# A change to a kernel

A Trainium2 kernel in raw Bass. Each change is traced through the code before it is run; then its result is given, and at the end why.

## The inputs

From the reference program:

~~~python
D_MODEL = 1024
BATCH = 1
SEQ = 256
DEPTH = 1
D_MIX = D_MODEL
CONV_WIDTH = D_MIX // 2
CONV_GROUPS = 8
CONV_K = 3
GLA_WIDTH = D_MIX - CONV_WIDTH
GLA_HEADS = 4
GLA_DV = GLA_WIDTH // GLA_HEADS
GLA_DK = GLA_DV // 2
GLA_RANK = 16
GLA_NORMALIZER = 16.0
GLA_CHUNK = 64
N_EXPERTS = 32
TOP_K = 4
D_FF = D_MODEL
SWIGLU_LIMIT = 7.0
SWIGLU_ALPHA = 1.702
MOE_BLOCK = 256
RMS_EPS = 1e-5
D_IN = 3 * CONV_WIDTH + 2 * GLA_HEADS * GLA_DK + 2 * GLA_WIDTH + GLA_RANK
kernel_name = "hybrid_conv_gla_moe_block"
_drawn_inputs = setup_inputs
def setup_inputs(seed: int = 0) -> dict:
    key = jax.random.key(seed)
    ks = jax.random.split(key, 17)
    f32 = jnp.float32
    def nrm(k, shape, scale):
        return jax.random.normal(k, shape, f32) * scale
    return {
        "x": nrm(ks[0], (BATCH, SEQ, D_MODEL), 1.0),
        "norm_mix_g": 1.0 + nrm(ks[1], (DEPTH, D_MODEL), 0.02),
        "w_in": nrm(ks[2], (DEPTH, D_MODEL, D_IN), D_MODEL ** -0.5),
        "conv_w": nrm(ks[3], (DEPTH, CONV_K, CONV_WIDTH), CONV_K ** -0.5),
        "w_gk_up": nrm(ks[4], (DEPTH, GLA_RANK, GLA_HEADS * GLA_DK), GLA_RANK ** -0.5),
        "b_gk_up": nrm(ks[5], (DEPTH, GLA_HEADS * GLA_DK), 0.1),
        "gla_norm_g": 1.0 + nrm(ks[6], (DEPTH, GLA_DV), 0.02),
        "w_out": nrm(ks[7], (DEPTH, D_MIX, D_MODEL), D_MIX ** -0.5),
        "norm_ffn_g": 1.0 + nrm(ks[8], (DEPTH, D_MODEL), 0.02),
        "w_router": nrm(ks[9], (DEPTH, D_MODEL, N_EXPERTS), D_MODEL ** -0.5),
        "b_router": nrm(ks[10], (DEPTH, N_EXPERTS), 0.01),
        "w_gate_up": nrm(ks[11], (DEPTH, N_EXPERTS, D_MODEL, 2 * D_FF), D_MODEL ** -0.5),
        "b_gate_up": nrm(ks[12], (DEPTH, N_EXPERTS, 2 * D_FF), 0.02),
        "w_down": nrm(ks[13], (DEPTH, N_EXPERTS, D_FF, D_MODEL), D_FF ** -0.5),
        "b_down": nrm(ks[14], (DEPTH, N_EXPERTS, D_MODEL), 0.02),
        "norm_final_g": 1.0 + nrm(ks[15], (D_MODEL,), 0.02),
    }
def setup_inputs(seed=0):
    import zlib
    import numpy as np
    out = dict(_drawn_inputs(seed))
    spreads = {}
    factors = {'gla_norm_g': 3.248,
     'b_router': 2.917,
     'b_gate_up': 6.225,
     'b_down': 7.204,
     'norm_final_g': 2.868}
    for name, (base, spread) in spreads.items():
        noise = np.random.default_rng([zlib.crc32(name.encode()), seed]).standard_normal(out[name].shape)
        drawn = base * np.exp(spread * noise) if base else spread * noise
        out[name] = jnp.asarray(drawn.astype(out[name].dtype))
    for name, factor in factors.items():
        out[name] = (out[name] * factor).astype(out[name].dtype)
    return out
~~~

## The kernel

This version passes the check below. Parts that the changes do not touch are left out, as marked.

~~~python
import numpy as np
import concourse.bass as bass
from concourse import mybir
from contextlib import ExitStack
P = 128
D = 1024
T = 256
TT = T // P
KT = D // P
CONV = 512
CT = CONV // P
TAPS = 3
HEADS = 4
DK = 64
DV = 128
PAIRS = HEADS // 2
CH = 64
NCH = T // CH
RANK = 16
QUAD = 32
# ... lines 21 to 28 left out
BLOCKS = T // SLOTS
EXTRA = T * TOP // SLOTS
# ... lines 31 to 33 left out
COL_BGK, COL_GLA, COL_CONV, COL_FFN = 0, 2, 3, 3 + TAPS * CT
# ... lines 35 to 108 left out
def build(nc, x, x_cols, cols_in, w_qk, w_in, w_gk_down, w_gk_up, w_out, w_router, b_router, w_expert, b_gate_up, w_down_last, b_down, norm_final_g, out):
# ... lines 110 to 119 left out
    with ctx:
        def sem(name):
            return ctx.enter_context(nc.semaphore(name))
# ... lines 123 to 138 left out
        y_t = at("y_t", [P, KT, T], 8192)
# ... lines 140 to 145 left out
        (p_t, bdn, gates_t, bias_t, ident, ones, before, slot1, gates, rank1, chosen, table,
         cols, ss, ss3, rest, root, var, lnv, rstd, tmp2, eps_c, one_c, n_items, cnt, more, block_c, boff_c, exp_c, place, extra1,
         hot, n_f, lmax, four, ngt, ssh, minus_half) = row((
             ("p_t", [P, T], f32), ("bdn", [P, HALF], f32), ("gates_t", [P, TT, P], f32),
             ("bias_t", [P, 2, F // P, E], f32), ("ident", [P, P], f32),
             ("ones", [P, P], f32), ("before", [P, P], f32), ("slot1", [P, P], f32), ("gates", [P, TT, E], f32),
# ... lines 152 to 154 left out
             ("eps_c", [P, 1], f32), ("one_c", [P, 1], f32), ("n_items", [1, 2], i32), ("cnt", [E, 1], f32),
# ... lines 156 to 166 left out
        gk, la, lb, e_neg, e_rem, k_rem, reset, wgk, gkl = row((
            ("gk", [P, PAIRS, T], f32), ("la", [P, PAIRS, T], f32), ("lb", [P, PAIRS, T], f32),
            ("e_neg", [P, PAIRS, T], f32), ("e_rem", [P, PAIRS, T], f32), ("k_rem", [P, PAIRS, T], f32),
            ("reset", [P, PAIRS * NCH, CH], f32), ("wgk", [P, KT, QUAD], f32), ("gkl", [P, T], f32)),
            slot_at(6), slot_end(6))
        qk, k_dec, q_dec, e_pos, k_row, wgu = row((
            ("qk", [P, 2, PAIRS, T], f32), ("k_dec", [P, PAIRS, 2, T], f32), ("q_dec", [P, PAIRS, T], f32),
            ("e_pos", [P, PAIRS, T], f32), ("k_row", [P, TT, PAIRS * P], f32), ("wgu", [P, PAIRS, P], f32)),
            slot_at(7), slot_end(7))
        h_sums = at("h_sums", [P, 4, 4, P], slot_at(6))
        parts_of = at("parts_of", [P, PARTS, 2, P], slot_at(6) + 8192)
        w_sum = at("w_sum", [P, 4, 2 * P], slot_at(6) + 12288)
        v_row, state, sc = row((
            ("v_row", [P, TT, HEADS * DV], f32), ("state", [P, NCH - 1, PAIRS, 2, DV], f32),
            ("sc", [P, TT, HEADS, P], f32)), slot_at(8), slot_end(8))
        g_t, sil, conv, u_t = row((
            ("g_t", [P, HEADS, T], f32), ("sil", [P, HEADS, T], f32), ("conv", [P, CT, T], f32),
# ... lines 184 to 189 stand in the diff
            ("g_h", [P, GPAD + KT * T], f32), ("u_pad", [P, CT, T + TAPS - 1], f32), ("wr", [P, KT, E], f32),
            ("wr_g", [P, KT, E], f32), ("bc", [P, T], f32), ("parts_sb", [P, P], f32),
            ("ident4", [P, E], f32)), slot_at(10), slot_end(10))
        y_sums = at("y_sums", [P, 2, 4, P], slot_at(10) + 4 * (GPAD + KT * T))
        g_mix = g_h[:, 0:KT]
        h_t = g_h[:, GPAD:GPAD + KT * T].rearrange("p (k t) -> p k t", k=KT)
        y_out = at("y_out", [P, TT, D], slot_at(SPARE[0]))
        g_bc = at("g_bc", [P, D], slot_at(SPARE[0]) + 8192)
        slot1x = at("slot1x", [P, BLOCKS, P], slot_at(SPARE[0]) + 12288)
        act_last = at("act_last", [P, F // P, SLOTS], slot_at(SPARE[0]) + 14336)
        x_t_last = at("x_t_last", [P, KT, SLOTS], slot_at(SPARE[1]))
        p_t_last = at("p_t_last", [P, T], slot_at(SPARE[1]) + 2048)
        def act_of(it):
            return act_last if isinstance(it, int) and it == E - 1 else act
        def x_t_of(it):
# ... lines 205 to 207 left out
        bank = [ctx.enter_context(nc.psum_tensor(f"bank{i}", [P, 512], f32)) for i in range(4)]
# ... lines 209 to 231 left out
        s_ol = sem("o_log_ready")
# ... lines 233 to 248 left out
        s_part = sem("block_product_kept")
        s_quad = sem("quadrant_ready")
        s_gk = sem("gk_ready")
        s_gkb = sem("gk_biased")
        s_ln = sem("softplus_ready")
        s_cs = sem("log_sums_ready")
        s_ex = sem("decays_ready")
        s_dec = sem("decayed_ready")
        s_kt = sem("k_transposed")
        s_krow = sem("k_row_ready")
        s_kv = sem("kv_ready")
        s_st = sem("state_ready")
        s_sc = sem("scores_ready")
        s_sck = sem("scores_kept")
        s_mask = sem("scores_masked")
        s_o = sem("o_ready")
# ... lines 265 to 270 stand in the diff
        s_ys = sem("y_sum_ready")
        s_wsum = sem("out_weight_sum_ready")
        s_xo = sem("out_product_added")
        s_op = sem("out_projected")
        s_x2 = sem("x2_ready")
        s_parts = sem("partial_logits_ready")
        s_partk = sem("partial_logits_kept")
        s_id4 = sem("stacked_identity_ready")
        s_lg = sem("logits_ready")
        s_lgk = sem("logits_less_max")
        s_le = sem("logits_exp")
        s_cho = sem("chosen_ready")
        s_rk = sem("ranked")
        s_cnt = sem("counted")
        s_more = sem("more_ready")
# ... lines 286 to 316 left out
        s_zl = sem("last_z_half_ready")
        s_yl = sem("last_half_added")
        s_gb = sem("g_final_broadcast")
        s_gbk = sem("g_final_ready")
        s_xg2 = sem("x3_times_g")
        s_sq = sem("x3_squared")
        s_xgx = sem("x3_times_g_again")
        s_sqx = sem("x3_squared_again")
        s_tot = sem("x3_mean_square_ready")
        s_pow = sem("x3_rstd_ready")
        s_fin = sem("out_ready_dve")
        s_fin1 = sem("out_ready_act")
        s_slot1x = sem("slot_table_ready")
        s_out = sem("out_stored")
        s_dve = sem("dve_step")
# ... lines 332 to 337 stand in the diff
        def chunk_view(c, k):
            return ring[mix_slot(c)][:, :].rearrange("p (k n) -> p k n", k=k)
        def w_block(c, m, half):
            return chunk_view(BLOCKED[c], KT)[:, 4 * half:4 * half + 4, 2 * P * m:2 * P * (m + 1)]
        def h_block(half, t):
            return h_t[:, 4 * half:4 * half + 4, t * P:(t + 1) * P]
        def out_block(m, half):
            k = slice(0, CT) if half else slice(CT, KT)
            return ring[mix_slot(WO)][:, :].rearrange("p (q k c) -> p q k c", q=2, k=KT)[:, m, k, :]
        def y_block(half, t):
            k = slice(0, CT) if half else slice(CT, KT)
            return y_t[:, k, t * P:(t + 1) * P]
        def quad_of(x, m, t):
            return x[:, 2 * m:2 * m + 2, t * P:(t + 1) * P]
        out_a, out_b, out_c, out_d = (bank[i][:, 0:2 * P] for i in (5, 6, 7, 4))
# ... lines 353 to 357 left out
        def _(sp):
            for i, (k0, k1) in enumerate(FIRST_KS):
                c = slice(GPAD + k0 * T if i else 0, GPAD + k1 * T)
# ... lines 361 to 366 left out
            for c in range(1, MIX_CHUNKS):
# ... lines 368 to 372 left out
                if c == VV:
                    h = slice(0, CHUNK // 2)
                    sp.dma_start(ring[mix_slot(VV)][:, h], src[:, h]).then_inc(s_v0, 16)
                    h = slice(CHUNK // 2, CHUNK)
# ... lines 377 to 379 left out
            def load(it, j, e, c=slice(0, CHUNK)):
                at_c = slice(j % 2 * CHUNK + c.start, j % 2 * CHUNK + c.stop)
# ... lines 382 to 392 left out
                                         w_expert[ds(first + odd, 1), i].rearrange("e p n -> p (e n)")).then_inc(
                                             s_slot[signal_slot(InLoop(first, odd), 2 * i)], 16)
            for g in [0, 1, 2, 6, 7, 3, 4, 5] + list(range(8, len(LOAD_ORDER))):
                it, j = LOAD_ORDER[g]
                if it in PAIRED:
                    if g == LOOP_FROM * ITEM_CHUNKS:
                        load_loop()
                    continue
                if g > 0:
                    if g < 5:
                        sp.wait_ge(s_prod, PRODUCTS * g)
                    elif g == 5:
                        sp.wait_ge(s_quad, QUADS * len(BLOCKED))
                    elif g == 6:
                        sp.wait_ge(s_o, 2)
# ... lines 408 to 414 stand in the diff
                    elif g == 10:
                        sp.wait_ge(s_op, 2)
                    elif g == 11:
                        sp.wait_ge(s_lg, 2)
                    elif g not in IN_PARTS:
                        sp.wait_ge(s_used, g - RING + 1)
                    if g in IN_PARTS:
                        parts = IN_PARTS[g]
                        for p in range(parts):
                            if g == 10:
                                if p == 1:
                                    sp.wait_ge(s_op, 3)
                            elif p == parts - 1:
                                sp.wait_ge(s_used, g - RING + 1)
                            elif g == RING:
# ... lines 430 to 432 left out
                            load(it, j, it, slice(p * CHUNK // parts, (p + 1) * CHUNK // parts))
                    elif (it, j) in PIECES:
                        ends = PIECES[it, j]
                        for p in range(len(ends) - 1):
                            c = slice(ends[p], ends[p + 1])
                            at_c = slice(j % 2 * CHUNK + ends[p], j % 2 * CHUNK + ends[p + 1])
# ... lines 439 to 463 left out
        def _(pool):
            steps = [0]
            def link(ins):
                steps[0] += 1
                ins.then_inc(s_pool, 1)
                pool.wait_ge(s_pool, steps[0])
            pool.memset(ones[:, :], 1.0).then_inc(s_ones, 1)
# ... lines 471 to 474 left out
            link(pool.memset(eps_c[:, :], EPS))
# ... lines 476 to 482 left out
            link(pool.affine_select(out=before[:, :], in_=ones[:, :], compare_op=ALU.is_gt, fill=0.0,
# ... lines 484 to 498 left out
            for t in range(TT):
                pool.affine_select(out=sc[:, t, :, :], in_=sc[:, t, :, :], compare_op=ALU.is_ge, fill=0.0,
                                   base=0, pattern=[[0, HEADS], [1, P]], channel_multiplier=-1).then_inc(s_mask, 1)
# ... lines 502 to 505 left out
            for t in range(TT):
                c = slice(t, t + 1)
# ... lines 508 to 510 left out
        def _(act_e):
            act_e.preload_act_table_set("natural_log_exp_and_others")
            for i, (k0, k1) in enumerate(FIRST_KS):
                c = slice(k0 * HALF, k1 * HALF)
# ... lines 515 to 521 left out
            def rsqrt(t, total, plus):
                roots[0] += 1
                c = slice(t, t + 1)
                act_e.activation(lnv[:, c], total, ACT.Ln, scale=1.0 / D, bias=plus).then_inc(s_lv, 1)
                act_e.wait_ge(s_lv, roots[0])
                act_e.activation(root[:, c], lnv[:, c], ACT.Exp, scale=-0.5).then_inc(s_rs, 1)
# ... lines 528 to 530 left out
            square_sum(1, y_t[:, 0:4, :].rearrange("p k t -> p (k t)"))
            for t in range(TT):
                act_e.wait_ge(s_ss, t + 1)
                rsqrt(t, ss[:, t:t + 1], eps_c[:, 0:1])
# ... lines 535 to 537 left out
            for i in range(SPLITS):
                c = slice(i % 2 * HALF, (i % 2 + 1) * HALF)
                act_e.dma_start(bdn[i * E:(i + 1) * E, :], b_down[0][:, c]).then_inc(s_bias, 16)
            def keep_v(n):
                i = PROJ[n][1]
                act_e.wait_ge(s_pj, n + 1)
                act_e.activation(v_row[:, i, :], bank[n % 4][:, :], ACT.Copy, scale=rstd[:, i:i + 1]).then_inc(s_pk, 1)
# ... lines 545 to 547 left out
            act_e.activation(lb[:, :, :], la[:, :, :], ACT.Exp, scale=-1.0).then_inc(s_sp, 1)
            act_e.wait_ge(s_sp, 2)
            act_e.activation(la[:, :, :], lb[:, :, :], ACT.Ln, bias=one_c[:, 0:1]).then_inc(s_ln, 1)
            keep_v(3)
            act_e.wait_ge(s_cs, 1)
            act_e.activation(e_pos[:, :, :], lb[:, :, :], ACT.Exp, scale=1.0 / NORMALIZER).then_inc(s_ex, 1)
            act_e.activation(e_neg[:, :, :], lb[:, :, :], ACT.Exp, scale=-1.0 / NORMALIZER).then_inc(s_ex, 1)
            act_e.activation(e_rem[:, :, :], gk[:, :, :], ACT.Exp, scale=1.0 / NORMALIZER).then_inc(s_ex, 1)
# ... lines 556 to 558 left out
                act_e.copy(parts_of[:, p, :, :], src).then_inc(s_part, 1)
            def keep_parts(c):
                act_e.wait_ge(s_quad, QUADS * c)
                keep_part(c, 0, 1, acc_a)
                keep_part(c, 1, 3, acc_c)
                keep_part(c, 2, 4, acc_d)
                keep_part(c, 3, 5, acc_a)
            keep_parts(0)
            act_e.preload_act_table_set("sigmoid_and_others")
            act_e.wait_ge(s_quad, QUADS)
            act_e.activation(sil[:, :, :], g_t[:, :, :], ACT.Sigmoid).then_inc(s_sg, 1)
            act_e.preload_act_table_set("natural_log_exp_and_others")
            keep_parts(1)
            for i in range(2):
                act_e.wait_ge(s_o, i + 1)
# ... lines 574 to 586 stand in the diff
                c0 = k0 % 4 * P
                act_e.copy(h_t[:, k0:k1, t * P:(t + 1) * P],
                           dst_bank[:, c0:c0 + (k1 - k0) * P].rearrange("p (a t) -> p a t", t=P)).then_inc(s_trA, 1)
            def square_part(i, c0, c1, junk):
                act_e.activation(junk, xs[:, 1, c0:c1], ACT.Square, accum_out=ss3[:, i:i + 1]).then_inc(s_ss, 1)
            keep_x2(0, 0, 0, 4, bank[0])
            keep_x2(1, 1, 0, 4, bank[5])
            act_e.wait_ge(s_xo, 9)
            square_part(0, 0, 512, h_t[:, 4:8, P:T])
            act_e.wait_ge(s_x2, 1)
            square_sum(0, out_sum[:, :, :].rearrange("p k n -> p (k n)"))
            act_e.wait_ge(s_ss, TT + 2)
            rsqrt(0, ss[:, 0:1], eps_c[:, 0:1])
            keep_x2(2, 0, 4, 8, bank[3])
            act_e.wait_ge(s_parts, 1)
# ... lines 602 to 611 left out
            act_e.activation(ex[:, :, :], ex[:, :, :], ACT.Exp).then_inc(s_le, 1)
# ... lines 613 to 619 left out
            def keep_p_t(it):
                act_e.wait_ge(s_pt, it + 1)
                act_e.copy(p_t_of(it)[:, :], bank[3][:, 0:T]).then_inc(s_ptk, 1)
# ... lines 623 to 625 left out
            def sigmoid(it, h):
                act_e.wait_ge(s_gl, it * 2 + (h + 1))
                act_e.activation(act_of(it)[:, 4 * h:4 * h + 4, :], gu_b[:, 0, :, :], ACT.Sigmoid, scale=ALPHA).then_inc(s_sig, 1)
# ... lines 629 to 656 left out
            def squares(h, t, done, junk):
                c = slice(h * QUARTER, (h + 1) * QUARTER)
# ... lines 659 to 694 left out
            def scale(t, c0, c1):
                act_e.activation(y_out[:, t, c0:c1], y_out[:, t, c0:c1], ACT.Copy, scale=rstd[:, t:t + 1]).then_inc(s_fin1, 1)
            act_e.wait_ge(s_xg2, 3)
            act_e.wait_ge(s_pow, 1)
            scale(0, 0, HALF)
            act_e.wait_ge(s_pow, 2)
            scale(1, 0, QUARTER)
            scale(1, HALF, HALF + QUARTER)
        @block.vector
        def _(dve):
            steps = [0]
            def link(ins):
                steps[0] += 1
                ins.then_inc(s_dve, 1)
                dve.wait_ge(s_dve, steps[0])
            made = [0]
            def rstd_of(t, total, plus):
                c = slice(t, t + 1)
                dve.tensor_scalar(var[:, c], total, -0.5 / D, plus, ALU.mult, ALU.add).then_inc(s_rstd, 1)
                dve.wait_ge(s_rs, made[0] // 3 + 1)
                dve.wait_ge(s_rstd, made[0] + 1)
                dve.scalar_tensor_tensor(out=tmp2[:, c], in0=root[:, c], scalar=root[:, c], in1=var[:, c],
                                         op0=ALU.mult, op1=ALU.mult).then_inc(s_rstd, 1)
                dve.wait_ge(s_rstd, made[0] + 2)
                dve.scalar_tensor_tensor(out=rstd[:, c], in0=tmp2[:, c], scalar=1.5, in1=root[:, c],
                                         op0=ALU.add, op1=ALU.mult).then_inc(s_rstd, 1)
                dve.wait_ge(s_rstd, made[0] + 3)
                made[0] += 3
            for i, (k0, k1) in enumerate(FIRST_KS):
                dve.wait_ge(s_xc[i], 16)
                for k in range(k0, k1):
                    dve.tensor_scalar(h_t[:, k, :], h_t[:, k, :], g_mix[:, k:k + 1], None, ALU.mult).then_inc(s_h, 1)
            dve.wait_ge(s_cols, 16)
            dve.wait_ge(s_const, 1)
            for t in range(TT):
                dve.wait_ge(s_ss, t + 1)
                rstd_of(t, ss[:, t:t + 1], -0.5 * EPS)
                dve.tensor_scalar(diag[:, t, :], ident[:, :], rstd[:, t:t + 1], None, ALU.mult).then_inc(s_diag, 1)
            dve.wait_ge(s_bc, 1)
            dve.tensor_copy(bc[:, :], bank[7][:, 0:T]).then_inc(s_bck, 1)
            dve.wait_ge(s_bck, 1)
            def twice(row):
                return row[:, :].rearrange("p (a t) -> p a t", a=1).broadcast_to([P, 2, T])
            def keep_scaled(n):
                what, i = PROJ[n]
                dve.wait_ge(s_pj, n + 1)
                if what == "gk":
                    dve.tensor_tensor(gkl[:, :], bank[n % 4][:, 0:T], bc[:, :], ALU.mult).then_inc(s_pkd, 1)
                    return
                dve.tensor_tensor(qk[:, i, :, :], two_tiles(n), twice(bc), ALU.mult).then_inc(s_pkd, 1)
            def scale_h(t):
                dve.wait_ge(s_pj, PROJ.index((VV, t)) + 1)
                c = slice(t * P, (t + 1) * P)
                dve.tensor_tensor(h_t[:, :, c], h_t[:, :, c], bc[:, c].rearrange("p (k t) -> p k t", k=1).broadcast_to([P, KT, P]),
                                  ALU.mult).then_inc(s_hs, 1)
# ... lines 750 to 756 left out
            def sum_2(c):
                dve.wait_ge(s_sum, SUMS * c + 1)
                dve.wait_ge(s_prod, PRODUCTS * c + 1)
                dve.tensor_tensor(w_block(c, 0, 0), w_sum[:, :, :], w_block(c, 0, 0), ALU.subtract).then_inc(s_sum, 1)
            def sum_4(c):
                dve.wait_ge(s_sum, SUMS * c + 3)
                dve.wait_ge(s_prod, PRODUCTS * c + 2)
                dve.tensor_tensor(w_block(c, 0, 1), w_block(c, 0, 1), w_block(c, 0, 0), ALU.subtract).then_inc(s_sum, 1)
            def quadrant(c, m, t, product, src, part):
                dst = quad_of((g_t, u_t, u_pad[:, :, TAPS - 1:], y_t)[c], m, t)
                dve.wait_ge(s_prod, PRODUCTS * c + product)
                ins = dve.tensor_tensor(dst, src, parts_of[:, part, :, :], ALU.add)
                if BLOCKED[c] in (CC, BB):
                    link(ins)
                    ins = dve.tensor_tensor(dst, dst, quad_of(u_t if BLOCKED[c] == CC else conv, m, t), ALU.mult)
# ... lines 772 to 788 left out
            for a in range(PAIRS):
                ins = dve.tensor_scalar(gk[:, a, :], bank[4][:, a * T:(a + 1) * T], cols[:, a:a + 1], None, ALU.add)
# ... lines 791 to 796 left out
            link(dve.tensor_tensor_scan(out=lb[:, :, :].rearrange("p a t -> p (a t)"),
                                        data0=reset[:, :, :].rearrange("p a t -> p (a t)"),
                                        data1=la[:, :, :].rearrange("p a t -> p (a t)"),
                                        initial=0.0, op0=ALU.mult, op1=ALU.add))
# ... lines 801 to 806 left out
            dve.scalar_tensor_tensor(out=q_dec[:, :, :], in0=qk[:, 0, :, :], scalar=DK ** -0.5, in1=e_pos[:, :, :],
                                     op0=ALU.mult, op1=ALU.mult).then_inc(s_dec, 1)
            dve.wait_ge(s_ex, 2)
            dve.tensor_tensor(k_dec[:, :, 0, :], qk[:, 1, :, :], e_neg[:, :, :], ALU.mult).then_inc(s_dec, 1)
            dve.wait_ge(s_ex, 3)
            dve.tensor_tensor(k_rem[:, :, :], qk[:, 1, :, :], e_rem[:, :, :], ALU.mult).then_inc(s_dec, 1)
# ... lines 813 to 819 left out
            sum_2(0)
# ... lines 821 to 824 left out
            sum_4(0)
# ... lines 826 to 833 left out
            def keep_scores(b):
                dve.wait_ge(s_sc, b + 1)
                src = bank[5 + b][:, :].rearrange("p (a t c) -> p t a c", a=PAIRS, t=TT)
                for c in range(2):
                    r = slice(CH * c, CH * (c + 1))
                    dve.tensor_copy(sc[r, :, b:HEADS:2, r], src[r, :, :, r]).then_inc(s_sck, 1)
            for n in range(NCH - 1):
                dve.wait_ge(s_kv, n + 1)
                kv = bank[(6, 7, 4)[n]][:, :].rearrange("p (a b v) -> p a b v", a=PAIRS, b=2)
                for b in range(2):
                    r = slice(DK * b, DK * (b + 1))
                    if n == 0:
                        ins = dve.tensor_copy(state[r, 0, :, b, :], kv[r, :, b, :])
                    else:
                        for a in range(PAIRS):
                            last = (n + 1) * CH - 1
                            ins = dve.scalar_tensor_tensor(out=state[r, n, a, b, :], in0=state[r, n - 1, a, b, :],
                                                           scalar=e_pos[r, a, last:last + 1], in1=kv[r, a, b, :],
                                                           op0=ALU.mult, op1=ALU.add)
# ... lines 853 to 856 left out
            sum_2(1)
            sum_4(1)
# ... lines 859 to 862 left out
            dve.scalar_tensor_tensor(out=sil[:, :, :], in0=sil[:, :, :], scalar=cols[:, COL_GLA:COL_GLA + 1], in1=g_t[:, :, :],
                                     op0=ALU.mult, op1=ALU.mult).then_inc(s_sil, 1)
# ... lines 865 to 868 left out
            def convolve(i):
                for j in range(TAPS):
                    for c in range(2 * i, 2 * i + 2):
                        w = cols[:, COL_CONV + j * CT + c:COL_CONV + j * CT + c + 1]
                        src = u_pad[:, c, j:j + T]
                        if j == 0:
                            ins = dve.tensor_scalar(conv[:, c, :], src, w, None, ALU.mult)
                        else:
                            ins = dve.scalar_tensor_tensor(out=conv[:, c, :], in0=src, scalar=w, in1=conv[:, c, :],
                                                           op0=ALU.mult, op1=ALU.add)
                    link(ins)
            dve.wait_ge(s_late, 16 * 2)
            dve.tensor_tensor(wr_g[:, :, :], wr[:, :, :],
                              cols[:, COL_FFN:COL_FFN + KT].rearrange("p (k a) -> p k a", a=1).broadcast_to([P, KT, E]),
                              ALU.mult).then_inc(s_wr, 1)
            dve.tensor_reduce(ident4[:, :], ident[:, :].rearrange("p (c e) -> p e c", c=SPLITS), AX.X, ALU.add).then_inc(s_id4, 1)
            dve.wait_ge(s_slot[mix_slot(WO)], 16)
            dve.tensor_tensor(out_sum[:, :, :], out_block(1, 0), out_block(1, 1), ALU.add).then_inc(s_wsum, 1)
            dve.tensor_tensor(out_block(1, 0), out_block(0, 0), out_block(1, 0), ALU.subtract).then_inc(s_wsum, 1)
            sum_2(2)
            sum_4(2)
            dve.wait_ge(s_quad, 2 * QUADS)
            quad_11(2)
            sum_1(3)
            sum_3(3)
            quad_22(2)
            quad_21(2)
            dve.wait_ge(s_quad, 2 * QUADS + 3)
            convolve(1)
# ... lines 898 to 914 stand in the diff
            quad_21(3)
            quad_12(3)
            LAST_BLOCK = PRODUCTS * len(BLOCKED)
            dve.wait_ge(s_quad, QUADS * len(BLOCKED))
            dve.tensor_tensor(h_block(0, 1), y_block(1, 1), y_block(0, 1), ALU.subtract).then_inc(s_ys, 1)
            dve.wait_ge(s_ys, 1)
            dve.tensor_tensor(y_sums[:, 1, :, :], y_block(1, 1), y_sums[:, 0, :, :], ALU.subtract).then_inc(s_ys, 1)
            dve.wait_ge(s_ys, 3)
            dve.wait_ge(s_prod, LAST_BLOCK)
            dve.tensor_tensor(h_block(1, 1), y_block(1, 0), y_sums[:, 1, :, :], ALU.subtract).then_inc(s_ys, 1)
            def add_product(m, t, src):
                c = slice(2 * P * m, 2 * P * (m + 1))
                dve.tensor_tensor(xs[:, t, c], xs[:, t, c], src, ALU.add).then_inc(s_xo, 1)
            dve.wait_ge(s_prod, LAST_BLOCK + 1)
            add_product(0, 0, out_a)
# ... lines 930 to 955 left out
            def choose(t):
                link(dve.scalar_tensor_tensor(out=lg[:, t, :], in0=bank[4][:, t * E:(t + 1) * E], scalar=rstd[:, t:t + 1],
                                              in1=br_bc[:, :], op0=ALU.mult, op1=ALU.add))
# ... lines 959 to 962 left out
            def rank_and_place(t):
                dve.wait_ge(s_rk, t + 1)
                link(dve.scalar_tensor_tensor(out=rank1[:, t, :], in0=bank[5][:, t * E:(t + 1) * E], scalar=1.0,
                                              in1=chosen[:, t, :], op0=ALU.add, op1=ALU.mult))
                dve.tensor_scalar(p_row[:, t, :], slot1[:, 0:SLOTS], rank1[:, t, 0:1], rstd[:, t:t + 1],
                                  ALU.is_equal, ALU.mult).then_inc(s_p0, 1)
# ... lines 969 to 979 left out
            link(dve.tensor_scalar(rest[:, 0:1], rest[:, 1:2], 1.0 / D, EPS, ALU.mult, ALU.add))
            dve.tensor_scalar(rest[:, 1:2], rest[:, 0:1], -0.5, None, ALU.mult).then_inc(s_rest, 1)
# ... lines 982 to 984 left out
            dve.tensor_copy(h_t[:, 6:8, P:T], bank[6][:, 2 * P:4 * P].rearrange("p (a t) -> p a t", a=2)).then_inc(s_trD, 1)
# ... lines 986 to 993 left out
            link(dve.tensor_tensor(ex[:, :, :], ex[:, :, :], chosen[:, :, :], ALU.mult))
            link(dve.tensor_reduce(ngt[:, :], ex[:, :, :], AX.X, ALU.add))
            link(dve.reciprocal(ngt[:, :], ngt[:, :]))
            dve.tensor_tensor(gates[:, :, :], ex[:, :, :],
                              ngt[:, :].rearrange("p (t a) -> p t a", a=1).broadcast_to([P, TT, E]), ALU.mult).then_inc(s_gtk, 1)
            dve.wait_ge(s_gtk, 1)
            def place_rows(e, slots):
                for t in range(TT):
                    dve.tensor_scalar(p_row[:, t, :], slots, rank1[:, t, ds(e, 1)], rstd[:, t:t + 1],
                                      ALU.is_equal, ALU.mult)
            def place_gates(e, slots2):
                for t in range(TT):
                    ins = dve.tensor_scalar(p_gate[:, t, :], slots2, rank1[:, t, ds(e, 1)],
                                            gates[:, t, ds(e, 1)], ALU.is_equal, ALU.mult)
                ins.then_inc(s_p, 1)
            def keep_turned(it):
                dve.wait_ge(s_xT, it + 1)
                g = cols[:, COL_FFN:COL_FFN + KT].rearrange("p (a f s) -> p a f s", a=2, s=1)
                dve.tensor_tensor(x_t_of(it)[:, :, :].rearrange("p (a f) s -> p a f s", a=2),
                                  bank[3][:, :].rearrange("p (f a s) -> p a f s", f=4, a=2),
                                  g.broadcast_to([P, 2, 4, SLOTS]), ALU.mult).then_inc(s_xt, 1)
            dve.tensor_copy(gates4[:, :, :, :], gates[:, :, :].rearrange("p t (a e) -> p t a e", a=1)
                            .broadcast_to([P, TT, SPLITS, E])).then_inc(s_gtk, 1)
            for i in range(2):
                dve.wait_ge((s_xT_a, s_xT)[i], 1)
                f = slice(2 * i, 2 * i + 2)
                dve.tensor_tensor(x_t[:, :, :].rearrange("p (a f) s -> p a f s", a=2)[:, :, f, :],
                                  bank[(2, 4)[i]][:, 0:256].rearrange("p (f a s) -> p a f s", f=2, a=2),
                                  cols[:, COL_FFN:COL_FFN + KT].rearrange("p (a f s) -> p a f s", a=2, s=1)[:, :, f, :]
                                  .broadcast_to([P, 2, 2, SLOTS]), ALU.mult).then_inc((s_xt_a, s_xt)[i], 1)
            place_gates(0, slot1[:, :])
            dve.wait_ge(s_gt, 1)
            dve.tensor_copy(gates_t[:, :, :], bank[6][:, 0:T].rearrange("e (t p) -> e t p", t=TT)).then_inc(s_gtk, 1)
# ... lines 1027 to 1030 left out
            def place_extras():
# ... lines 1032 to 1039 left out
                link(dve.scalar_tensor_tensor(out=place[:, :], in0=place[:, :], scalar=1.0, in1=more[:, :],
                                              op0=ALU.add, op1=ALU.mult))
# ... lines 1042 to 1049 left out
            def activate_half(it, e, h):
# ... lines 1051 to 1062 left out
                dve.scalar_tensor_tensor(out=gu_b[:, 1, :, :], in0=gu_b[:, 1, :, :], scalar=1.0,
                                         in1=gu_b[:, 0, :, :], op0=ALU.add, op1=ALU.mult).then_inc(s_um, 1)
                dve.wait_ge(s_sig, it * 2 + (h + 1))
                dve.wait_ge(s_um, it * 2 + (h + 1))
                dve.tensor_tensor(act_of(it)[:, 4 * h:4 * h + 4, :], act_of(it)[:, 4 * h:4 * h + 4, :], gu_b[:, 1, :, :],
                                  ALU.mult).then_inc(s_av, 1)
# ... lines 1069 to 1092 left out
            def times_g(h, t, done):
                def part(x):
                    return x.rearrange("p (a n) -> p a n", a=2)[:, :, h * QUARTER:(h + 1) * QUARTER]
                dve.tensor_tensor(part(y_out[:, t, :]), y2[t][:, :, h * QUARTER:(h + 1) * QUARTER], part(g_bc[:, :]),
                                  ALU.mult).then_inc(done, 1)
# ... lines 1098 to 1126 left out
            link(dve.tensor_scalar(tmp2[:, :], ssh[:, 0, :], 1.0 / D, EPS, ALU.mult, ALU.add))
            def mean_square(t):
                c = slice(t, t + 1)
                dve.wait_ge(s_sq, 3 + t)
                dve.tensor_scalar(var[:, c], ssh[:, 1, c], 1.0 / D, tmp2[:, c], ALU.mult, ALU.add).then_inc(s_tot, 1)
# ... lines 1132 to 1136 left out
            dve.tensor_scalar(y_out[:, 0, HALF:D], y_out[:, 0, HALF:D], rstd[:, 0:1], None, ALU.mult).then_inc(s_fin, 1)
            dve.wait_ge(s_pow, 2)
            for nn in range(2):
                c0 = nn * HALF + QUARTER
                dve.scalar_tensor_tensor(out=y_out[:, 1, c0:c0 + QUARTER], in0=y2[1][:, nn, QUARTER:HALF], scalar=rstd[:, 1:2],
                                         in1=g_bc[:, c0:c0 + QUARTER], op0=ALU.mult, op1=ALU.mult).then_inc(s_fin, 1)
        @block.tensor
        def _(pe):
            mm = nc.tensor.matmul
            pe.wait_ge(s_ones, 1)
            for _ in range(8):
                mm(bank[7][:, 0:P], ones[:, :], ones[:, :], start=True, stop=True)
            pe.wait_ge(s_const, 1)
            def project_gk():
                pe.wait_ge(s_small, 16 * 2)
                for r in range(KT * QUAD // P):
                    for c in range(P // QUAD):
                        k = r * (P // QUAD) + c
                        ins = mm(bank[2][c * QUAD:(c + 1) * QUAD, 0:T], wgk[:, k, :], h_t[:, k, :],
                                 start=r == 0, stop=r == KT * QUAD // P - 1)
                ins.then_inc(s_pj, 1)
            def project_v(t, ks):
                w = chunk_view(VV, KT)
                for k in ks:
# ... lines 1161 to 1166 left out
                    ins = mm(bank[(3, 0)[t]][:, :], h_t[:, k, t * P:(t + 1) * P], w[:, k, :], start=k == 0, stop=k == KT - 1)
                if KT - 1 in ks:
                    ins.then_inc(s_pj, 1)
            def multiply(acc, w, h, first, last):
                for m in range(2):
                    for k in range(4):
                        ins = mm(acc[:, m, :], w[:, k, m * P:(m + 1) * P], h[:, k, :],
                                 start=first and m == 0 and k == 0, stop=last and k == 3, skip_group_check=True)
                ins.then_inc(s_prod, 1)
            def project_blocked(c):
                quads, parts, sums = QUADS * c, PARTS * c, SUMS * c
                pe.wait_ge(s_slot[mix_slot(BLOCKED[c])], 16)
                if c == 0:
                    pe.wait_ge(s_pkd, 3)
                    pe.wait_ge(s_hs, 1)
                else:
                    pe.wait_ge(s_part, parts)
                    pe.wait_ge(s_quad, quads - 3)
                multiply(acc_a, w_block(c, 0, 0), h_block(0, 0), True, False)
                multiply(acc_b, w_block(c, 0, 1), h_block(1, 0), True, True)
                pe.wait_ge(s_sum, sums + 1)
                if c == 0:
                    pe.wait_ge(s_pk, 1)
                    pe.wait_ge(s_ts, 1)
# ... lines 1191 to 1196 stand in the diff
                    pe.wait_ge(s_ts, 2)
                multiply(acc_d, w_block(c, 1, 0), h_sums[:, 1, :, :], True, False)
                pe.wait_ge(s_sum, sums + 3)
                pe.wait_ge(s_part, parts + 1)
                if c == 0:
                    pe.wait_ge(s_ts, 3)
                multiply(acc_a, w_block(c, 0, 0), h_sums[:, 2, :, :], False, True)
                pe.wait_ge(s_part, parts + 3)
                if c == 0:
                    pe.wait_ge(s_ts, 4)
                multiply(acc_d, w_block(c, 1, 1), h_sums[:, 3, :, :], False, True)
                pe.wait_ge(s_sum, sums + 4)
                if c == 1:
                    pe.wait_ge(s_st, 3)
                elif c == 3:
                    pe.wait_ge(s_slot[mix_slot(WO)], 16)
                multiply(acc_c, w_block(c, 0, 1), h_block(1, 1), False, True)
            def project_qk(ms, ks):
                w = chunk_view(QK, KT)
                for k in ks:
                    pe.wait_ge(s_h, k + 1)
                    for m in ms:
                        ins = mm(bank[m // 2][:, m % 2 * T:(m % 2 + 1) * T], w[:, k, m * P:(m + 1) * P], h_t[:, k, :],
# ... lines 1220 to 1230 left out
            for t in range(TT):
                ins = mm(bank[7][:, t * P:(t + 1) * P], ones[:, :], diag[:, t, :], start=True, stop=True)
# ... lines 1233 to 1235 left out
            for a in range(PAIRS):
                ins = mm(bank[4][:, a * T:(a + 1) * T], wgu[:, a, :], gkl[:, :], start=True, stop=True)
# ... lines 1238 to 1248 left out
            def outer(n, a):
                r = slice(CH * (n % 2), CH * (n % 2 + 1))
                for b in range(2):
                    h = 2 * a + b
                    ins = mm(bank[(6, 7, 4)[n]][DK * b:DK * (b + 1), h * DV:(h + 1) * DV],
                             k_row[r, n // 2, a * P + b * DK:a * P + (b + 1) * DK],
                             v_row[r, n // 2, h * DV:(h + 1) * DV], start=True, stop=True)
# ... lines 1256 to 1262 left out
            for b in range(2):
                if b == 1:
                    pe.wait_ge(s_st, 1)
                r = slice(DK * b, DK * (b + 1))
                for a in range(PAIRS):
                    for t in range(TT):
                        for c in range(2):
                            c0 = (a * TT + t) * P + c * CH
                            tokens = slice(t * P + c * CH, t * P + (c + 1) * CH)
                            ins = mm(bank[5 + b][c * CH:(c + 1) * CH, c0:c0 + CH], k_dec[r, a, 0, tokens],
# ... lines 1273 to 1275 left out
            pe.wait_ge(s_mask, 2)
            for b in range(2):
                for a in range(PAIRS):
                    for t in range(TT):
                        h = 2 * a + b
                        c0 = a * T + t * P
                        mm(bank[(7, 4)[b]][:, c0:c0 + P], v_row[:, t, h * DV:(h + 1) * DV], sc[:, t, h, :],
                           start=a == 0 and t == 0, stop=False, skip_group_check=True)
            for a in range(PAIRS):
                for n in range(1, NCH):
                    for b in range(2):
                        r = slice(DK * b, DK * (b + 1))
                        c0 = a * T + n * CH
                        ins = mm(bank[(7, 4)[b]][:, c0:c0 + CH], state[r, n - 1, a, b, :], q_dec[r, a, n * CH:(n + 1) * CH],
                                 start=False, stop=a == 1 and n == NCH - 1, skip_group_check=True)
# ... lines 1291 to 1302 stand in the diff
            def multiply_rows(acc, y, w, first, last):
                for k in range(CT):
                    ins = mm(acc, y[:, k, :], w[:, k, :], start=first and k == 0, stop=last and k == CT - 1, skip_group_check=True)
                ins.then_inc(s_prod, 1)
            def out_project_blocked():
                multiply_rows(out_a, y_block(0, 0), out_block(0, 0), True, False)
                pe.wait_ge(s_wsum, 1)
                pe.wait_ge(s_ys, 1)
                multiply_rows(out_c, y_sums[:, 0, :, :], out_sum, True, False)
                pe.wait_ge(s_quad, QUADS * 3 + 3)
                multiply_rows(out_b, y_block(1, 0), out_block(0, 1), True, True)
                pe.wait_ge(s_wsum, 2)
                pe.wait_ge(s_ys, 2)
                multiply_rows(out_d, h_block(0, 1), out_block(1, 0), True, False)
                pe.wait_ge(s_ys, 3)
# ... lines 1318 to 1326 left out
            def out_project(t, q, js):
# ... lines 1328 to 1332 left out
                for k in js:
                    ins = mm(dst[:, c0:c0 + 256], y_t[:, k, t * P:(t + 1) * P], w[:, k, :], start=k == 0, stop=k == KT - 1)
# ... lines 1335 to 1341 left out
            def logits(t, k0, k1):
                for k in range(k0, k1):
                    ins = mm(bank[4][:, t * E:(t + 1) * E], h_t[:, k, t * P:(t + 1) * P], wr_g[:, k, :],
# ... lines 1345 to 1347 left out
            def logits_in_parts():
                for i in range(KT // SPLITS):
                    for c in range(SPLITS):
                        k = i * SPLITS + c
                        ins = mm(bank[4][c * E:(c + 1) * E, P:2 * P], wr_g[:, k, :], h_t[:, k, 0:P],
                                 start=i == 0, stop=i == KT // SPLITS - 1)
                ins.then_inc(s_parts, 1)
            def sum_parts():
                pe.wait_ge(s_partk, 1)
                mm(bank[4][:, 0:E], parts_sb[:, :], ident4[:, :], start=True, stop=True).then_inc(s_lg, 1)
            def gather(ts=range(TT)):
                for t in ts:
                    for a in range(2):
                        ins = mm(bank[3][a * SLOTS:(a + 1) * SLOTS, :], p_row[:, t, :], xs[:, t, a * HALF:(a + 1) * HALF],
# ... lines 1362 to 1388 left out
            mm(bank[5][:, 0:E], before[:, :], chosen[:, 0, :], start=True, stop=True).then_inc(s_rk, 1)
# ... lines 1390 to 1399 left out
            mm(bank[5][:, E:2 * E], ones[:, :], chosen[:, 0, :], start=True, stop=False)
            gather([0])
            pe.wait_ge(s_cho, 2)
            mm(bank[5][:, E:2 * E], before[:, :], chosen[:, 1, :], start=False, stop=True).then_inc(s_rk, 1)
            for t in range(TT):
                ins = mm(bank[7][0:E, 256:257], chosen[:, t, :], ones[:, 0:1], start=t == 0, stop=t == TT - 1)
# ... lines 1406 to 1429 left out
            def count_extras():
                pe.wait_ge(s_more, 1)
                mm(bank[3][0:E, 0:nb], before[0:E, 0:E], more[:, :], start=True, stop=True)
                mm(bank[3][0:E, nb:2 * nb], ones[0:E, 0:E], more[:, :], start=True, stop=True)
                mm(bank[3][0:1, 64:64 + nb], ones[0:E, 0:1], more[:, :], start=True, stop=True).then_inc(s_pref, 1)
            def fill_table():
                pe.wait_ge(s_hot, 1)
                for a in range(2):
                    for b in range(nb):
                        ins = mm(bank[3][0:1, 128 + a * EXTRA:128 + (a + 1) * EXTRA],
# ... lines 1440 to 1442 left out
            def start_sums():
                pe.wait_ge(s_gtk, 3)
                pe.wait_ge(s_bias, 16 * (1 + SPLITS))
                for t in range(TT):
                    for nn in range(2):
                        i = 2 * t + nn
                        mm(y_ps[t][nn][:, :], gates_t[i * E:(i + 1) * E, t, :], bdn[i * E:(i + 1) * E, :],
                           start=False, stop=False, skip_group_check=True, tile_position=(i * E, 0))
            def gate_up(it, j, ks):
# ... lines 1452 to 1456 left out
                for kk in ks:
# ... lines 1458 to 1462 left out
                    for a in range(2):
                        ins = mm(bank[h][a * SLOTS:(a + 1) * SLOTS, :], x_t_of(it)[:, k, :], w[:, kk, a, :],
# ... lines 1465 to 1471 left out
            def down(it, j, ks):
# ... lines 1473 to 1476 left out
                for kk in ks:
# ... lines 1478 to 1480 left out
                    for a in range(2):
                        ins = mm(bank[0][a * SLOTS:(a + 1) * SLOTS, :], act_of(it)[:, k, :], w[:, kk, a, :],
# ... lines 1483 to 1508 left out
            def scatter(it):
# ... lines 1510 to 1514 left out
                for t in range(TT):
                    for nn in range(2):
                        r = slice(nn * SLOTS, (nn + 1) * SLOTS)
                        mm(y_ps[t][nn][:, :], p_t_of(it)[r, t * P:(t + 1) * P], z[r, :],
                           start=first, stop=False, skip_group_check=True).then_inc(s_y, 1)
            def products(it, following):
# ... lines 1521 to 1555 left out
                if known in ROWS_AT:
                    t = ROWS_AT.index(known)
                    for nn in range(2):
                        mm(y_ps[t][nn][:, :], ident[:, :], xs[:, t, nn * HALF:(nn + 1) * HALF],
                           start=False, stop=False, skip_group_check=True)
            def broadcast_g(h):
                for k in range(4 * h, 4 * h + 4):
                    ins = mm(bank[3][:, k % 4 * P:(k % 4 + 1) * P], ident[0:KT, k:k + 1].broadcast_to([KT, P]), g8[:, :],
                             start=True, stop=True)
                ins.then_inc(s_gb, 1)
            def down_half(h, ks):
                w = ring[expert_slot(E - 1, 4 + h)][:, :].rearrange("p (k a n) -> p k a n", k=KT, a=2)
                for k in ks:
                    if k * BY_K in PIECES[E - 1, 4 + h]:
                        pe.wait_ge(s_piece[E - 1, 4 + h][PIECES[E - 1, 4 + h].index(k * BY_K)], 16)
                    for a in range(2):
                        ins = mm(bank[1 - h][a * SLOTS:(a + 1) * SLOTS, 0:QUARTER], act_last[:, k, :], w[:, k, a, :],
                                 start=k == 0, stop=k == KT - 1)
                return ins
            def scatter_half(h, done):
                for t in range(TT):
                    for nn in range(2):
                        r = slice(nn * SLOTS, (nn + 1) * SLOTS)
                        c = slice(h * QUARTER, (h + 1) * QUARTER)
                        mm(y_ps[t][nn][:, c], p_t_last[r, t * P:(t + 1) * P], z[r, c],
# ... lines 1581 to 1649 left out
def _lay_out(inputs):
# ... lines 1651 to 1656 left out
    g_mix = np.pad(np.asarray(inputs["norm_mix_g"]).reshape(KT, P).T, ((0, 0), (0, GPAD - KT)))
    columns = np.asarray(inputs["x"])[0].T.reshape(KT, P, T).transpose(1, 0, 2).reshape(P, KT * T)
    first = [np.concatenate([g_mix, columns[:, 0:FIRST_KS[0][1] * T]], axis=1)]
    laid["x_cols"] = np.concatenate([b.reshape(-1) for b in first + [columns[:, k0 * T:k1 * T] for k0, k1 in FIRST_KS[1:]]])
    down = np.zeros((P, KT, QUAD), w.dtype)
    down[:, :, 0:RANK] = w[:, :, 6 * CONV:6 * CONV + RANK]
    laid["w_gk_down"] = down.reshape(P, KT * QUAD)
    up = np.zeros((P // QUAD, QUAD, HEADS * DK), w.dtype)
    up[:, 0:RANK] = np.asarray(inputs["w_gk_up"])[0]
    laid["w_gk_up"] = up.reshape(P, HEADS * DK)
# ... lines 1667 to 1679 left out
def kernel(**inputs):
# ... lines 1681 to 1691 left out
    args.append(nc.dram_tensor("out", (1, T, D), _mybir.dt.float32, kind="ExternalOutput").ap())
# ... lines 1693 to 1695 left out
~~~

## The check

Each version is built for the chip and then run in the instruction-level simulator with its race detector on. The run must end, and the outputs must be finite and agree with the reference within bounds. A version can fail by a data race, a semaphore race, a deadlock, NaN or inf, wrong values, a read of memory that it has not written, or a refusal by the build. The simulator fills memory that was never written with NaN and refuses most reads of bytes that still belong to an earlier tile.

## Change 1, to the kernel above

~~~diff
--- before.py
+++ after.py
@@ -184,6 +184,7 @@
             ("u_t", [P, CT, T], f32)), slot_at(9), slot_end(9))
         o_r = g_t
         o_sq = y_t[:, 0:CT, :]
+        root_o = y_t[:, CT, :]
         junk = at("junk", [P, D], slot_at(9))
         diag = at("diag", [P, TT, P], slot_at(9) + 2 * 4096)
         g_h, u_pad, wr, wr_g, bc, parts_sb, ident4 = row((
@@ -265,6 +266,8 @@
         s_osq = sem("o_squared")
         s_ms = sem("o_mean_ready")
         s_or = sem("o_rsqrt_ready")
+        s_orb = sem("o_rsqrt_spread")
+        s_osil = sem("o_times_silu_ready")
         s_sg = sem("sigmoid_of_g_ready")
         s_sil = sem("silu_ready")
         s_ygla = sem("y_gla_ready")
@@ -332,6 +335,7 @@
         s_pool = sem("pool_step")
         PROJ = [(QK, 0), (QK, 1), ("gk", 0), (VV, 0), (VV, 1)]
         OUT_BANK = (1, 2, 7)
+        ROOT_BANK = (6, 5, 7, 4)
         TURN_BANK = ((0, 3), (5, 6))
         def two_tiles(n):
             return bank[n % 4][:, :].rearrange("p (a t) -> p a t", a=2)
@@ -408,7 +412,7 @@
                     elif g == 7:
                         sp.wait_ge(s_o, 2)
                     elif g == 8:
-                        sp.wait_ge(s_ygla, 2)
+                        sp.wait_ge(s_ygla, HEADS)
                         sp.wait_ge(s_quad, QUADS * len(BLOCKED))
                     elif g == 9:
                         sp.wait_ge(s_prod, PRODUCTS * (len(BLOCKED) + 1))
@@ -574,13 +578,10 @@
                 act_e.activation(o_sq[:, 2 * i:2 * i + 2, :], bank[(7, 4)[i]][:, :].rearrange("p (a t) -> p a t", a=2),
                                  ACT.Square).then_inc(s_osq, 1)
             keep_parts(2)
-            for i in range(2):
-                act_e.wait_ge(s_ms, i + 1)
-                o = o_r[:, 2 * i:2 * i + 2, :]
-                act_e.activation(o, bank[5 + i][:, :].rearrange("p (a t) -> p a t", a=2), ACT.Ln,
-                                 scale=1.0 / DV, bias=eps_c[:, 0:1]).then_inc(s_ol, 1)
-                act_e.wait_ge(s_ol, i + 1)
-                act_e.activation(o, o, ACT.Exp, scale=-0.5).then_inc(s_or, 1)
+            act_e.wait_ge(s_ms, 1)
+            act_e.activation(root_o, bank[5][:, 0:T], ACT.Ln, scale=1.0 / DV, bias=eps_c[:, 0:1]).then_inc(s_ol, 1)
+            act_e.wait_ge(s_ol, 1)
+            act_e.activation(root_o, root_o, ACT.Exp, scale=-0.5).then_inc(s_or, 1)
             keep_parts(3)
             def keep_x2(n, t, k0, k1, dst_bank):
                 act_e.wait_ge(s_tr, n + 1)
@@ -898,17 +899,20 @@
             quad_12(2)
             dve.wait_ge(s_quad, 2 * QUADS + 4)
             convolve(0)
-            sum_2(3)
-            sum_4(3)
             dve.wait_ge(s_sil, 1)
             for i in range(2):
                 r = slice(2 * i, 2 * i + 2)
-                dve.wait_ge(s_or, i + 1)
-                link(dve.tensor_tensor(o_r[:, r, :], bank[(7, 4)[i]][:, :].rearrange("p (a t) -> p a t", a=2),
-                                       o_r[:, r, :], ALU.mult))
-                dve.tensor_tensor(y_t[:, CT + i:KT:2, :], o_r[:, r, :], sil[:, i:HEADS:2, :],
-                                  ALU.mult).then_inc(s_ygla, 1)
-            dve.wait_ge(s_ygla, 2)
+                dve.wait_ge(s_o, i + 1)
+                dve.tensor_tensor(o_r[:, r, :], bank[(7, 4)[i]][:, :].rearrange("p (a t) -> p a t", a=2), sil[:, i:HEADS:2, :],
+                                  ALU.mult).then_inc(s_osil, 1)
+            sum_2(3)
+            sum_4(3)
+            dve.wait_ge(s_osil, 2)
+            for h in range(HEADS):
+                dve.wait_ge(s_orb, h + 1)
+                dve.scalar_tensor_tensor(out=y_t[:, CT + h // 2 + 2 * (h % 2), :], in0=o_r[:, h, :], scalar=1.0 / QUAD,
+                                         in1=bank[ROOT_BANK[h]][:, 0:T], op0=ALU.mult, op1=ALU.mult).then_inc(s_ygla, 1)
+            dve.wait_ge(s_ygla, HEADS)
             dve.tensor_tensor(y_sums[:, 0, :, :], y_block(0, 1), y_block(0, 0), ALU.subtract).then_inc(s_ys, 1)
             quad_11(3)
             quad_22(3)
@@ -1191,6 +1195,8 @@
                 else:
                     pe.wait_ge(s_quad, quads)
                 multiply(acc_c, w_sum, h_sums[:, 0, :, :], True, False)
+                if c == 3:
+                    spread_o_roots()
                 pe.wait_ge(s_sum, sums + 2)
                 if c == 0:
                     pe.wait_ge(s_pk, 2)
@@ -1291,12 +1297,19 @@
                         if a == 1 and n == NCH - 1:
                             ins.then_inc(s_o, 1)
             project_blocked(2)
-            for i in range(2):
-                pe.wait_ge(s_osq, i + 1)
-                mm(bank[5 + i][:, :], ones[:, :], o_sq[:, 2 * i:2 * i + 2, :].rearrange("p a t -> p (a t)"),
-                   start=True, stop=True).then_inc(s_ms, 1)
+            pe.wait_ge(s_osq, 2)
+            for h in range(HEADS):
+                ins = mm(bank[5][h * QUAD:(h + 1) * QUAD, 0:T], ones[:, 0:QUAD], o_sq[:, h, :], start=True, stop=True)
+            ins.then_inc(s_ms, 1)
+            def spread_o_roots():
+                pe.wait_ge(s_or, 1)
+                pe.wait_ge(s_osil, 2)
+                for h in range(HEADS):
+                    r = slice(h * QUAD, (h + 1) * QUAD)
+                    mm(bank[ROOT_BANK[h]][:, 0:T], ones[r, :], root_o[r, :],
+                       start=True, stop=True, tile_position=(h * QUAD, 0)).then_inc(s_orb, 1)
             project_blocked(3)
-            pe.wait_ge(s_ygla, 2)
+            pe.wait_ge(s_ygla, HEADS)
             def idle(n):
                 for _ in range(n):
                     mm(bank[1][:, 0:P], ones[:, :], before[:, :], start=True, stop=True)
~~~

### Trace

1. The diff, in order:
   - `root_o = y_t[:, CT, :]`: a new name for block 4 of y_t, 256 columns on 128 partitions.
   - Semaphores `s_orb` and `s_osil` are added, plus `ROOT_BANK = (6, 5, 7, 4)`.
   - SP, g == 8: the wait becomes `s_ygla >= 4`.
   - ACT: two Ln/Exp pairs into `o_r` become one pair from `bank[5][:, 0:T]` into `root_o`, with `s_ol` 1 and `s_or` 1.
   - DVE: `o_r` is now o times sil (`s_osil` 1, 2), placed before `sum_2(3)`. Four per-head operations then read the root banks and write blocks of y_t, with `s_ygla` 1 to 4.
   - PE in `project_blocked`, c == 3: a call to `spread_o_roots()` after the acc_c product.
   - PE before `project_blocked(3)`: four 32-column matmuls into the quadrants of bank 5 with `s_ms` 1, then the definition of the spread; the later wait is `s_ygla >= 4`.

2. The mean-square matmuls. For h = 0..3 the output is `bank[5][32h:32h+32, 0:256]`, with stationary `ones[:, 0:QUAD]` (K = 128, M = 32) and moving `o_sq[:, h, :]`. Each `start=True` write covers its own quadrant, and by the Trainium skill's PSUM page the zero region is bank times quadrants written, so no head clears another. `project_gk` writes 32-partition slices in the same form. `pe.wait_ge(s_osq, 2)` covers both ACT squares. One increment on the last matmul stands for all four, since matmuls complete in program order. The scores in bank 5 were kept before the masks, and PE waited `s_mask` 2 before the o products; the Pool wait between lies in lines left out.

3. The ACT chain. It waits `s_ms` 1, runs Ln from bank 5 into root_o, waits `s_ol` 1, then runs Exp in place and raises `s_or` to 1. Partitions 32h..32h+31 now all hold the root of head index h. Does the Ln overwrite live bytes in y_t block 4? The printed early use is `y_t[:, 0:4, :]`, and the c = 3 quadrants reach only `2*m:2*m+2`, blocks 0 to 3. Any earlier use of block 4 is in lines left out.

4. Head order. Old: o_r index 2i + a went to y block CT + i + 2a, with sil index i + 2a. New: h = 2i + a gives `CT + h // 2 + 2 * (h % 2)`, the same block, and `sil[:, i:HEADS:2, :]` is unchanged. o_sq has the same index, so the quadrant of head h carries the right root. The matmul sums 32 equal rows, and `1.0 / QUAD` undoes this. The values are right if the accesses are ordered.

5. o_r is g_t. Does o_r overwrite g_t before sil has read it? `dve.wait_ge(s_sil, 1)` stands in front, and that increment is on the operation with `in1=g_t`. ACT no longer writes o_r. The product reads banks 7 and 4 after `s_o` 1 and 2. Could the DVE read meet the ACT Square on bank 7 or 4? DVE has already passed `s_quad >= 2 * QUADS + 4`. The last quadrants of block 2 add parts that ACT keeps in `keep_parts(2)`, after both Squares on its FIFO queue. The bodies of quad_12(2) and its fellows are left out, but `quadrant` reads `parts_of`.

6. The spread. PE waits `s_or` 1 (ACT has finished reading bank 5 and writing root_o) and `s_osil` 2 (DVE has finished reading banks 7 and 4). The four writes go to banks 6, 5, 7, 4, from row tiles 0, 32, 64, 96. Do two row tiles share a bank? No, all four differ. The acc banks are deduced from the c = 0 waits: `s_pkd` 3 frees 0, 1, 2, `s_pk` 1 frees bank 3 and `s_pk` 2 frees bank 0, so they lie in 0 to 3. `tile_position=(h * QUAD, 0)` matches operands starting at partition 32h, like `start_sums`.

7. Deadlock? PE at the spread needs `s_or`, hence `s_ms`, issued before `project_blocked(3)`, and ACT's keep_parts(2), which hangs on block 2 and the quadrants of the blocks before it, on nothing of block 3. It needs `s_osil` 2, which DVE issues before `sum_2(3)`, with nothing from block 3's later products in front. The `sums + 1` wait is met by sum_1(3), printed earlier. ACT reaches keep_parts(3) after `s_or`. No cycle appears.

8. The DVE per-head loop, by hand.
   - h = 0: `dve.wait_ge(s_orb, 1)`, reads o_r[:, 0, :] and bank 6, and writes `y_t[:, CT + 0 + 0, :]`, block 4, all 128 partitions.
   - h = 1: waits 2, writes block 6.
   - h = 2: waits 3, writes block 5.
   - h = 3: waits 4, writes block 7.

   Who else touches block 4? root_o is `y_t[:, CT, :]`, exactly block 4. PE's matmul for h = 1 reads `root_o[32:64, :]`, h = 2 reads 64:96 and h = 3 reads 96:128, all issued after the one that raises `s_orb` to 1.

9. Does any wait order those three reads before the h = 0 write? The waits on DVE ahead of it are `s_osil` 2 (its own), the sums' waits on `s_prod` up to PRODUCTS * 3 + 2 (both before the acc_c product), and `s_orb` 1. The first two come before the spread, and the third marks only matmul h = 0. PE waits for nothing from DVE between the four matmuls. So the write of partitions 32..127 of block 4 is unordered with three PE reads of the same bytes. The overlap is real: after `s_orb` 1, matmuls 1 to 3 are still running or not yet begun, and DVE can start at once. A late read would take finished y values of head 0 in place of roots.

10. The rest of the loop: one PSUM input per DVE operation is legal. Bank reuse by `out_a` to `out_d` follows `s_ygla` 4. The c = 3 quadrants overwrite o_sq after `s_ygla` 4, which implies that `s_ms` was passed. These places are sound.

11. Weighing. The only fault found is the h = 0 write to `y_t[:, 4, :]` against the PE reads of `root_o` for h = 1, 2, 3. The missing ordering exists on every schedule, so the race detector should report it before any comparison of values; without it, wrong values would be the next symptom. The forecast is a data race on SBUF.

Verdict before the run: it fails with a data race (chance of passing: 4 in 100).

### Result

The version failed with a data race.

~~~text
RaceCondition: Single-core race (core 0)
WRITE(y_t_56) without proper synchronization with prior op READ(y_t_56) which is PE instruction #318, but this WRITE is only synchronized with PE instructions through #317.
Prior Instruction I-2110 :  PE Matmult out=[dt.float32@y0_set+512:[[1024, 128], [1, 256]]] in=[dt.float32@y_t_56_set+66560:[[2048, 32], [1, 256]], dt.float32@ones_71_set+4096:[[128, 32], [1, 128]]] start_tensor_calc=True stop_tensor_calc=True tile_size=(32, 128) tile_position=(32, 0)  update:S[o_rsqrt_spread]++1
Current Instruction I-1090 : DVE TensorScalarPtr wait:S[o_rsqrt_spread]>=1 out=[dt.float32@y_t_56_set+1024:[[2048, 128], [1, 256]]] in=[dt.float32@g_t_132_set:[[1024, 128], [1, 256]], 0.03125, dt.float32@y1_set:[[1024, 128], [1, 256]]] op0=AluOpType.mult reverse0=False op1=AluOpType.mult reverse1=False apply_transpose=False is_tensor_scalar_addr=False is_scalar_tensor_tensor=True is_tensor_tensor_scan=False negate_second_output=False  update:S[y_gla_ready]++1
~~~

## Trying a fix

Step 9 found this fault. I-1090 is the DVE write for h = 0; I-2110, at tile_position (32, 0), is the PE read for h = 1, instruction #318. The wait s_orb >= 1 covers PE only through #317. The first DVE write needs all four reads finished.

~~~diff
--- before.py
+++ after.py
@@ -909,6 +909,6 @@
             sum_4(3)
             dve.wait_ge(s_osil, 2)
+            dve.wait_ge(s_orb, HEADS)
             for h in range(HEADS):
-                dve.wait_ge(s_orb, h + 1)
                 dve.scalar_tensor_tensor(out=y_t[:, CT + h // 2 + 2 * (h % 2), :], in0=o_r[:, h, :], scalar=1.0 / QUAD,
                                          in1=bank[ROOT_BANK[h]][:, 0:T], op0=ALU.mult, op1=ALU.mult).then_inc(s_ygla, 1)
~~~

PE raises s_orb once per matmul, so the count of 4 orders every read of root_o before the h = 0 write to block 4 and also covers the four root banks. PE waits for nothing from DVE inside that loop, so the later wait adds no cycle. The remaining risk is a second fault hidden by the first, for example an earlier use of block 4 in left-out lines. The printed uses show none. Chance of passing: 88 in 100.

The patched version passed the check.

The run confirms that waiting for all four increments before the loop clears the race and that no further fault shows in the simulator; the patched version was not run on a chip. The patch cures the fault and keeps the whole change. It gives up the overlap of the DVE operations with the later spread matmuls. Doing the operation for h = 0 last would also order its write to block 4, with each of the others still on its own count.

## Why change 1 failed

The rule that decides the case comes from the code and the message: an increment on one matmul covers that matmul and earlier ones, not later ones. Before the change the roots lay in `o_r`, which ACT wrote and DVE read after `s_or`. PE read no root, and the y blocks were written over none.

On a chip the bytes are equally unprotected. The Trainium skill's architecture page calls unsynchronised access to the same memory a real hazard. By its TensorE page, row-tiled matmuls can start about 4 ns apart, so the window may be small; how often values would change was not run.

The trace in hindsight. The forecast was right, and by the real cause. Steps 8 and 9 decided it. The message confirms h = 1 exactly; h = 2 and 3 follow from the code.

Step 6 deduced the acc banks from waits, and steps 2, 3 and 5 met left-out lines. The patched version, which changes only the `s_orb` wait, settles in the simulator the doubts of steps 2 to 7 and 10: early use of block 4, the bank sharing, the head order and the 1/32 factor, and the absence of a deadlock.

To carry over. When a temporary is placed inside an output buffer and several instructions read slices of it, compare each write over it with every read of the bytes that it overwrites, and check that the waits before the write cover all those reads and not just the one that feeds the write.
